# A change to a kernel

A Trainium2 kernel in Tile. Each change is traced through the code before it is run; then its result is given, and at the end why.

## The inputs

From the reference program:

~~~python
D_MODEL = 1024
BATCH = 1
SEQ = 2048
DEPTH = 1
GRID_W = 64
CTX_LEN = 256
ATTN_WIDTH = 512
N_HEADS = 8
N_KV_HEADS = 2
HEAD_DIM = ATTN_WIDTH // N_HEADS
KV_REP = N_HEADS // N_KV_HEADS
KV_WIDTH = N_KV_HEADS * HEAD_DIM
CONV_WIDTH = D_MODEL - ATTN_WIDTH
CONV_HEADS = 8
CONV_K = 3
MIX_WIDTH = ATTN_WIDTH + CONV_WIDTH
IN_COLS = ATTN_WIDTH + 2 * KV_WIDTH + 3 * CONV_WIDTH
ROPE_THETA = 10000.0
ROPE_AXIS_DIM = HEAD_DIM // 2
ROPE_FREQS = ROPE_AXIS_DIM // 2
Q_BLOCK = 128
N_GROUPS = 4
EXPERTS_PER_GROUP = 8
N_EXPERTS = N_GROUPS * EXPERTS_PER_GROUP
TOP_K = 2
D_EXPERT = 768
MOE_BLOCK = 128
N_MOD = 6
EPS = 1e-6
kernel_name = "hybrid_gqa_shortconv_hmoe_dit_block"
_drawn_inputs = setup_inputs
def setup_inputs(seed: int = 0) -> dict:
    key = jax.random.key(seed)
    ks = jax.random.split(key, 21)
    f32 = jnp.float32
    L, D = DEPTH, D_MODEL
    def nrm(k, shape, scale):
        return jax.random.normal(k, shape, f32) * scale
    return {
        "x": nrm(ks[0], (BATCH, SEQ, D), 1.0),
        "c": nrm(ks[1], (BATCH, D), 1.0),
        "ctx": nrm(ks[2], (BATCH, CTX_LEN, D), 1.0),
        "c_ctx": nrm(ks[3], (D,), 1.0),
        "w_mod": nrm(ks[4], (L, D, N_MOD * D), 0.5 * D ** -0.5),
        "b_mod": nrm(ks[5], (L, N_MOD * D), 0.02),
        "norm1_g": 1.0 + nrm(ks[6], (L, D), 0.02),
        "w_in": nrm(ks[7], (L, D, IN_COLS), D ** -0.5),
        "q_norm_g": 1.0 + nrm(ks[8], (L, HEAD_DIM), 0.02),
        "k_norm_g": 1.0 + nrm(ks[9], (L, HEAD_DIM), 0.02),
        "conv_w": nrm(ks[10], (L, CONV_K, CONV_WIDTH), CONV_K ** -0.5),
        "attn_out_g": 1.0 + nrm(ks[11], (L, ATTN_WIDTH), 0.02),
        "conv_out_g": 1.0 + nrm(ks[12], (L, CONV_WIDTH), 0.02),
        "w_out": nrm(ks[13], (L, MIX_WIDTH, D), MIX_WIDTH ** -0.5),
        "norm2_g": 1.0 + nrm(ks[14], (L, D), 0.02),
        "w_group": nrm(ks[15], (L, D, N_GROUPS), D ** -0.5),
        "w_router": nrm(ks[16], (L, D, N_EXPERTS), D ** -0.5),
        "w_gate": nrm(ks[17], (L, N_EXPERTS, D, D_EXPERT), D ** -0.5),
        "w_up": nrm(ks[18], (L, N_EXPERTS, D, D_EXPERT), D ** -0.5),
        "w_down": nrm(ks[19], (L, N_EXPERTS, D_EXPERT, D), D_EXPERT ** -0.5),
        "final_g": 1.0 + nrm(ks[20], (D,), 0.02),
    }
def setup_inputs(seed=0):
    import zlib
    import numpy as np
    out = dict(_drawn_inputs(seed))
    spreads = {}
    factors = {'ctx': 4.595,
     'norm1_g': 5.696,
     'q_norm_g': 8.0,
     'k_norm_g': 8.0,
     'attn_out_g': 8.0,
     'conv_out_g': 8.0,
     'norm2_g': 4.683,
     'final_g': 2.944}
    for name, (base, spread) in spreads.items():
        noise = np.random.default_rng([zlib.crc32(name.encode()), seed]).standard_normal(out[name].shape)
        drawn = base * np.exp(spread * noise) if base else spread * noise
        out[name] = __import__('jax').numpy.asarray(drawn.astype(out[name].dtype))
    for name, factor in factors.items():
        out[name] = (out[name] * factor).astype(out[name].dtype)
    return out
~~~

## The kernel

This version passes the check below. Parts that the changes do not touch are left out, as marked.

~~~python
from contextlib import ExitStack
import numpy as np
import concourse.bass as bass
import concourse.tile as tile
from concourse import mybir
from concourse._compat import with_exitstack
F32 = mybir.dt.float32
F32R = mybir.dt.float32r
F16 = mybir.dt.float16
BF = mybir.dt.bfloat16
I32 = mybir.dt.int32
AF = mybir.ActivationFunctionType
OP = mybir.AluOpType
AX = mybir.AxisListType
ET = mybir.EngineType
P = 128
D = 1024
S = 2048
CTX = 256
KT = D // P
NT = S // P
KEYS = CTX + S
HEADS = 8
KVH = 2
HD = 64
CONV = 512
NE = 32
NG = 4
DE = 768
FT = DE // P
EPS = 1e-6
# ... lines 32 to 39 stand in the diff
def tile_block(ctx: ExitStack, tc: tile.TileContext, x, c, ctxt, c_ctx, w_mod, b_mod, norm1_g, w_in,
               q_norm_g, k_norm_g, conv_w, attn_out_g, conv_out_g, w_out, norm2_g, w_group, w_router,
               w_gate, w_up, w_down, final_g, rope_c, rope_s, out, caps=CAPS, stop=None, dump=None):
    nc = tc.nc
    V, A, T, G = nc.vector, nc.scalar, nc.tensor, nc.gpsimd
    def bc(src, off, n, parts=P):
        return bass.AP(tensor=src.tensor, offset=src.offset + off, ap=[[0, parts], [1, n]])
    per = ctx.enter_context(tc.tile_pool(name="per", bufs=1))
# ... lines 48 to 53 stand in the diff
    h2d = dram.tile([ROWS, D], F32, name="h2d")
    lists = dram.tile([NE * S, 2], I32, name="lists")
    jp = per.tile([P, P], F32, name="jp")
    G.iota(jp, pattern=[[1, P]], base=0, channel_multiplier=-1, allow_small_or_imprecise_dtypes=True)
    ident = per.tile([P, P], F32, name="ident")
    V.tensor_scalar(ident, jp, 0.0, None, op0=OP.is_equal)
    upper = per.tile([P, P], BF, name="upper")
    V.tensor_scalar(upper, jp, 0.0, None, op0=OP.is_gt)
# ... lines 62 to 65 left out
    blk = per.tile([P, P], F32, name="blk")
# ... lines 67 to 70 left out
    G.iota(iota32, pattern=[[1, NE]], base=0, channel_multiplier=0, allow_small_or_imprecise_dtypes=True)
    tokid = per.tile([P, NT], I32, name="tokid")
    G.iota(tokid, pattern=[[P, NT]], base=0, channel_multiplier=1)
    mhalf = per.tile([P, 16], F32, name="mhalf")
    V.memset(mhalf, -0.5)
    e64 = per.tile([P, 1], F32, name="e64")
    V.memset(e64, HD * EPS)
    AB = per.tile([P, 2, 2, KT], F32, name="AB")
    cols = per.tile([P, 48], F32, name="cols")
# ... lines 80 to 82 left out
        V.tensor_scalar(var, ss, scale, EPS, op0=OP.mult, op1=OP.add)
# ... lines 84 to 86 left out
    with ExitStack() as st:
        p0 = st.enter_context(tc.tile_pool(name="m0", bufs=1))
        wm = st.enter_context(tc.tile_pool(name="wm", bufs=3))
        ps = st.enter_context(tc.tile_pool(name="mps", bufs=1, space=bass.MemoryType.PSUM))
# ... lines 91 to 123 left out
    def load_split(stage, wh, wl, src, k, n):
        s_ = stage.tile([P, n], F32, name="wst")
        nc.sync.dma_start(s_, src)
        A.copy(wh[:, k, :], s_)
        V.tensor_sub(wl[:, k, :], s_, wh[:, k, :].bitcast(F32))
# ... lines 129 to 131 left out
    kvp = kv.enter_context(tc.tile_pool(name="kv", bufs=1))
    k1T = kvp.tile([P, KVH, KEYS], F32R, name="k1T")
# ... lines 134 to 137 left out
    with ExitStack() as st:
        wp = st.enter_context(tc.tile_pool(name="qw", bufs=1))
        stg = st.enter_context(tc.tile_pool(name="qstg", bufs=2))
        xp = st.enter_context(tc.tile_pool(name="qx", bufs=3))
        sp = st.enter_context(tc.tile_pool(name="qs", bufs=2))
        hp = st.enter_context(tc.tile_pool(name="qh", bufs=2))
        qp = st.enter_context(tc.tile_pool(name="qq", bufs=2))
        pp = st.enter_context(tc.tile_pool(name="qps", bufs=1, space=bass.MemoryType.PSUM))
        NQ = 768
        wh = wp.tile([P, KT, NQ], F32R, name="wh")
        wl = wp.tile([P, KT, NQ], F32R, name="wl")
# ... lines 149 to 177 left out
                hf = sp.tile([P, CH], F32, name="hf")
# ... lines 179 to 204 left out
            pq = pp.tile([P, 512], F32, name="pq", bufs=2) if lat else None
# ... lines 206 to 212 left out
        def head_norm(pq, pk, tt, lat):
# ... lines 214 to 233 left out
                zr = qp.tile([P, 10, HD], F32, name="zr")
# ... lines 235 to 243 left out
            if lat:
                qs = qp.tile([P, 8, 2, HD], F32R, name="qs")
# ... lines 246 to 248 left out
        def stacks(ks, qs, tt, lat):
            kt = tt + 2 if lat else tt
            tp = pp.tile([P, 2, 2, P], F32, name="tq", bufs=2)
# ... lines 252 to 256 left out
            if lat:
                qt = qp.tile([P, 8, P], F32, name="qt", bufs=1)
                for hb in range(2):
                    tq = pp.tile([P, 4, P], F32, name="tq", bufs=2)
# ... lines 261 to 264 left out
        xs = norm_load(-1)
# ... lines 266 to 268 left out
        xs = norm_load(0)
        pend = None
        for ch in range(-1, NCH):
            hh, hl = hcur
            lat = ch >= 0
            for j in range(CH // P):
                tt = max(ch, 0) * 2 + j
                z = project(hh, hl, j, lat)
                nw = head_norm(*z, tt, lat)
                if j == 0 and ch + 1 < NCH:
                    hcur = norm_T(xs, ch + 1)
                    if ch + 2 < NCH:
                        xs = norm_load(ch + 2)
                if pend is not None:
                    stacks(*pend)
                pend = (*nw, tt, lat)
        stacks(*pend)
        vm = qp.tile([P, 1], F32, name="vm")
        V.tensor_reduce(vm, vmx, axis=AX.X, op=OP.max)
# ... lines 288 to 293 left out
        V.tensor_scalar(vm2.bitcast(I32), vm2.bitcast(I32), 0x7F800000, None, op0=OP.bitwise_and)
# ... lines 295 to 298 left out
        V.tensor_scalar(eps_l, pb, 1024.0, None, op0=OP.mult)
# ... lines 300 to 311 left out
    with ExitStack() as st:
        qp = st.enter_context(tc.tile_pool(name="aq", bufs=3))
        ep = st.enter_context(tc.tile_pool(name="ae", bufs=3))
        sm = st.enter_context(tc.tile_pool(name="asm", bufs=2))
        op_ = st.enter_context(tc.tile_pool(name="ao", bufs=1))
        mp = st.enter_context(tc.tile_pool(name="amod", bufs=1))
        wp = st.enter_context(tc.tile_pool(name="cw", bufs=1))
        hp = st.enter_context(tc.tile_pool(name="ch", bufs=2))
        cp = st.enter_context(tc.tile_pool(name="cc", bufs=1))
# ... lines 321 to 327 stand in the diff
            cq, h = u
            q1[u] = qp.tile([P, QC], F32R, name="q1")
            q2[u] = qp.tile([HD + 1, QC], F32R, name="q2")
            qs = slice(cq * QC, (cq + 1) * QC)
            nc.sync.dma_start(q1[u].bitcast(F32), qTd[:, h, qs])
            nc.sync.dma_start(q2[u][0:HD].bitcast(F32), qTd[0:HD, h, qs])
        def max_piece(u, j, i):
            h = u[1]
# ... lines 336 to 343 stand in the diff
            V.tensor_reduce(m, rowmax[u], axis=AX.X, op=OP.max, negate=True)
            tq = pp.tile([P, 512], F32, name="ms")
            T.transpose(tq[0:4, 0:P], m, ident)
            mr = sm.tile([4, P], F32R, name="mr")
            V.tensor_scalar(mr, tq[0:4, 0:P], LIFT, None, op0=OP.add)
            nc.sync.dma_start(q2[u][HD:HD + 1, :].rearrange("a (j s) -> a j s", j=4).bitcast(F32), mr.bitcast(F32))
        pring, oraw = {}, {}
        def scores(u, d):
            g = u[1] // 4
            pf = ep.tile([P, 2, QC], F32, name="pf", bufs=2)
            ph = ep.tile([P, 2, QC], F16, name="ph")
            pl = ep.tile([P, 2, QC], F16, name="pl")
            for i in range(2):
                k = 2 * d + i
                ks = slice(k * P, (k + 1) * P)
                p_ = pp.tile([P, QC], F32, name="st", bufs=2)
# ... lines 360 to 365 left out
        def values(u, d):
# ... lines 367 to 370 left out
            po = oraw[u]
# ... lines 372 to 385 left out
        def finish_q(cq, j):
# ... lines 387 to 396 left out
            V.scalar_tensor_tensor(var, ss, 1.0 / HD, l2, op0=OP.mult, op1=OP.add)
            r = sm.tile([P, HEADS], F32, name="orr")
            G.tensor_tensor(r, var, mhalf[:, :HEADS], op=OP.pow)
# ... lines 400 to 402 left out
        def finish_t(cq, j, on):
            qt = cq * 4 + j
            tq = pp.tile([P, 512], F32, name="ms")
            oT = op_.tile([P, 4, P], F32, name="oT", bufs=2)
            for k in range(4):
                T.transpose(tq[:, k * P:(k + 1) * P], on[:, 2 * k:2 * k + 2].rearrange("p h d -> p (h d)"), ident)
# ... lines 409 to 416 stand in the diff
            for half in range(2):
                wh = wp.tile([P, KT, 6 * P], F32R, name="cwh")
                wl = wp.tile([P, KT, 6 * P], F32R, name="cwl")
                for k in range(KT):
                    s_ = cp.tile([P, 3, 2 * P], F32, name="cst")
                    nc.sync.dma_start(s_, w_in[0, k * P:(k + 1) * P, 768:2304].rearrange(
                        "p (j t) -> p j t", j=3)[:, :, half * 256:half * 256 + 256])
                    sv = s_.rearrange("p j t -> p (j t)")
                    A.copy(wh[:, k, :], sv)
                    V.tensor_sub(wl[:, k, :], sv, wh[:, k, :].bitcast(F32))
                    if half and k % 2:
                        yield
                def load_h(ch):
                    hh = hp.tile([P, KT, CH], F32R, name="hh")
                    hl = hp.tile([P, KT, CH], F32R, name="hl")
                    nc.sync.dma_start(hh.rearrange("p k t -> p (k t)").bitcast(F32), hs[ch, 0])
# ... lines 433 to 455 stand in the diff
                for ch in range(NCH):
                    hh, hl = nxt
                    if ch + 1 < NCH:
                        nxt = load_h(ch + 1)
                    cur = []
                    for c2 in range(2):
                        ct = half * 2 + c2
                        vb = cp.tile([P, CH + 2], F32, name=f"vb{c2}", bufs=2)
                        gb = cp.tile([P, CH + 1], F32, name=f"gb{c2}", bufs=2)
                        if prev is None:
# ... lines 466 to 494 left out
                for c2 in range(2):
# ... lines 496 to 498 left out
                    ct = half * 2 + c2
                    y, y2 = finish(ct, ve, prev[c2][1][:, CH:CH + 1], 1, S - 1, 0)
                    norm(ct, y, y2, 1, S - 1, 0)
        def mod2():
            for i in range(8):
# ... lines 504 to 513 left out
                pb = pp.tile([P, 512], F32, name="ms")
                T.matmul(pb[0:1, :], ones_f[:, 0:1], a, start=True, stop=True)
                br = mp.tile([1, 512], F32, name="br")
                nc.sync.dma_start(br, b_mod[0:1, cs])
                V.tensor_add(br, br, pb[0:1, :])
                nc.sync.dma_start(modrow[0:1, i * 512:(i + 1) * 512], br)
        mg, cg = mod2(), conv_gen()
        NU = len(units)
        for u in units[:2]:
            load_q(u)
# ... lines 524 to 530 stand in the diff
        for n, u in enumerate(units):
            if n + 2 < NU:
                load_q(units[n + 2])
            nx = units[n + 1] if n + 1 < NU else None
# ... lines 535 to 546 stand in the diff
                        finish_unit(units[n - 1])
                        if units[n - 1][1] == HEADS - 1:
                            tail += [(units[n - 1][0], j) for j in range(4)]
                else:
                    values(u, d - 1)
# ... lines 552 to 557 stand in the diff
        finish_unit(units[-1])
        for j in range(4):
            finish_t(units[-1][0], j, finish_q(units[-1][0], j))
        for _ in cg:
            pass
        for _ in mg:
            pass
    kv.close()
    if stop == "conv":
        nc.sync.dma_start(dump, mixT[4:8].rearrange("a p s -> (a p) s"))
        return
# ... lines 569 to 588 stand in the diff
        mp = st.enter_context(tc.tile_pool(name="om", bufs=2))
# ... lines 590 to 644 stand in the diff
            for b in range(2):
                tq = pp.tile([P, 4, P], F32, name="tq", bufs=2)
                for k in range(4):
                    T.transpose(tq[:, k, :], h2[:, (b * 4 + k) * P:(b * 4 + k + 1) * P], ident)
                A.copy(hT[:, b * 4:b * 4 + 4], tq)
            pl = pp.tile([P, NG + NE], F32, name="pl")
            for k in range(KT):
                T.matmul(pl, hT[:, k, :], wr[:, k, :], start=(k == 0), stop=(k == KT - 1))
            L = sp.tile([P, NG + NE], F32, name="L")
            V.tensor_copy(L, pl)
            def softmax(src, n, tag):
# ... lines 656 to 662 left out
                p_ = sp.tile([P, n], F32, name=tag + "p")
# ... lines 664 to 678 left out
            gw, goh = first_max(gp, NG, "gm")
# ... lines 680 to 711 left out
            slot = sp.tile([P, NE], F32, name="slot")
            V.tensor_add(slot, pr, base_e)
            for i in range(2):
                jk = sp.tile([P, NE], F32, name=f"jk{i}")
                df = sp.tile([P, 1], F32, name=f"df{i}")
                V.scalar_tensor_tensor(jk, slot, 1.0, OH[i], op0=OP.mult, op1=OP.mult, accum_out=df)
                di = sp.tile([P, 1], I32, name=f"di{i}")
                V.tensor_copy(di, df)
                w_ = G.indirect_dma_start(out=lists[:, :], out_offset=bass.IndirectOffsetOnAxis(ap=di[:, :1], axis=0),
                                          in_=ent[i], in_offset=None)
                for o in lw[1:]:
# ... lines 723 to 738 stand in the diff
        T.matmul(pc[0:NE, 0:1], ohacc, ones_f[:, 0:1], start=True, stop=True)
        T.matmul(pc[:, 64:64 + NE], ones_f, ohacc, start=True, stop=True)
        G.iota(cn[:, 0:1], pattern=[[0, 1]], base=0, channel_multiplier=1, allow_small_or_imprecise_dtypes=True)
        V.tensor_copy(cn[:, 1:2], pc[0:NE, 0:1])
        keyc = rt.tile([NE, 1], F32, name="keyc")
        V.scalar_tensor_tensor(keyc, cn[:, 1:2], float(NE), cn[:, 0:1], op0=OP.mult, op1=OP.subtract)
        keyr = rt.tile([NE, NE], F32, name="keyr")
        V.scalar_tensor_tensor(keyr, pc[0:NE, 64:64 + NE], float(NE), iota32[0:NE, :], op0=OP.mult, op1=OP.subtract)
        gtm = rt.tile([NE, NE], F32, name="gtm")
        rank = rt.tile([NE, 1], F32, name="rank")
        V.tensor_scalar(gtm, keyr, keyc, None, op0=OP.is_gt)
        V.tensor_reduce(rank, gtm, axis=AX.X, op=OP.add)
# ... lines 751 to 757 left out
        V.scalar_tensor_tensor(jk, R, 1.0, capr, op0=OP.mult, op1=OP.mult, accum_out=capc)
        ovf = rt.tile([NE, 1], F32, name="ovf")
        V.tensor_sub(ovf, cn[:, 1:2], capc)
        V.tensor_scalar(ovf, ovf, 0.0, 127.0, op0=OP.max, op1=OP.add)
        nbi = rt.tile([NE, 1], I32, name="nbi")
        V.tensor_copy(nbi, ovf)
        V.tensor_scalar(nbi, nbi, 7, None, op0=OP.arith_shift_right)
# ... lines 765 to 768 left out
        pd = pp.tile([P, 512], F32, name="tq", bufs=2)
# ... lines 770 to 774 left out
        G.iota(iob, pattern=[[1, MAXBLK]], base=0, channel_multiplier=0, allow_small_or_imprecise_dtypes=True)
# ... lines 776 to 781 left out
        off2 = rt.tile([NE, MAXBLK], F32, name="off2")
        V.scalar_tensor_tensor(off2, off, capc, b2, op0=OP.add, op1=OP.mult)
        pe = pp.tile([P, 512], F32, name="tq", bufs=2)
        T.matmul(pe[0:1, 0:NE], cn[:, 0:1], R, start=True, stop=True)
        T.matmul(pe[0:1, 32:32 + MAXBLK], cn[:, 0:1], b2, start=True, stop=True)
        T.matmul(pe[0:1, 96:96 + MAXBLK], ones_f[0:NE, 0:1], off2, start=True, stop=True)
        T.matmul(pe[0:1, 160:161], ones_f[0:NE, 0:1], nb, start=True, stop=True)
        tab = rt.tile([1, 161], I32, name="tab")
        V.tensor_copy(tab, pe[0:1, 0:161])
    if stop == "route":
        nc.sync.dma_start(dump[0:S, :], acc[0:S, :])
# ... lines 793 to 805 stand in the diff
                n = min(P, C - o)
                t = ip.tile([P, 2], I32, name=f"il{i}")
                row = e * S + o if start is None else e * S + start + o
# ... lines 809 to 897 stand in the diff
        sp = st.enter_context(tc.tile_pool(name="fs", bufs=4))
        fg = wp.tile([P, D], F32, name="fg")
        nc.scalar.dma_start(fg, bc(final_g, 0, D))
        o2 = out.rearrange("b s d -> (b s) d")
        for tt in range(NT):
            xt = xp.tile([P, D], F32, name="xt")
            nc.sync.dma_start(xt, acc[tt * P:(tt + 1) * P, :])
            ss = sp.tile([P, 1], F32, name="ss")
            o = xp.tile([P, D], F32, name="o")
            A.activation(o, xt, AF.Square, accum_out=ss)
            r = rstd_of(sp, ss, 1, 1.0 / D, "nf")
# ... lines 909 to 921 left out
def kernel(**inputs):
# ... lines 923 to 926 left out
    for name in _INS:
        a = np.ascontiguousarray(inputs[name])
        arrays[f"in_{name}_dram"] = a
        args.append(nc.dram_tensor(f"in_{name}_dram", a.shape, mybir.dt.from_np(a.dtype), kind="ExternalInput").ap())
    for name, a in zip(("rope_c", "rope_s"), _rope_tables()):
        arrays[f"in_{name}_dram"] = a
        args.append(nc.dram_tensor(f"in_{name}_dram", a.shape, F32, kind="ExternalInput").ap())
    args.append(nc.dram_tensor("out_0_dram", (1, S, D), F32, kind="ExternalOutput").ap())
# ... lines 935 to 938 left out
~~~

## The check

Each version is built for the chip and then run in the instruction-level simulator with its race detector on. The run must end, and the outputs must be finite and agree with the reference within bounds. A version can fail by a data race, a semaphore race, a deadlock, NaN or inf, wrong values, a read of memory that it has not written, or a refusal by the build. The simulator fills memory that was never written with NaN and refuses most reads of bytes that still belong to an earlier tile. Tile gives a tile its slot at its first write; tiles of one tag take their slots in the order in which the code first writes them, while other ready work may be reordered; a deadlock over slots is found when the kernel is built. The race detector takes semaphore waits and drains, with what follows from them, as order. Queue order serves between TensorE's matmuls and transposes, except in the row-tile case below; on another engine it does not order a compute instruction's write after an earlier compute instruction's read, whatever the distance. It also counts as data races, when nothing orders them, two engines on one PSUM bank and 32-partition quadrant, reads included; two matmuls from different row tiles of one tiling mode into one bank and quadrant; and two Pool instructions in which different Q7 cores both read or both write the same 16 partitions, the cores being counted from each operand's start partition. A wait on an engine's compute instruction covers its earlier compute instructions. Most reads of SBUF or PSUM bytes last written under another tensor's name are refused, padding included.

## Change 1, to the kernel above

~~~diff
--- before.py
+++ after.py
@@ -32,8 +32,10 @@
 CH = 256
 NCH = S // CH
 LIFT = 8.0
-CAPS = [208, 192, 184, 176, 176, 168, 168, 160, 160, 160, 152, 152, 152, 152, 144, 144,
-        144, 144, 136, 136, 136, 136, 128, 128, 128, 128, 128, 128, 128, 128, 128, 128]
+CAPS = [208, 200, 176, 172, 168, 164, 160, 156, 152, 152, 148, 144, 140, 140, 136, 136, 132, 132] + [128] * 14
+PLAN = [r for i in range(14) for r in (i, 18 + i)] + [14, 15, 16, 17]
+WS, XS = 4096.0, 2.0 ** -8
+RS = WS * XS
 ROWS = S + P
 MAXBLK = 64
 @with_exitstack
@@ -48,6 +50,8 @@
     dram = ctx.enter_context(tc.tile_pool(name="dram", bufs=1, space=bass.MemoryType.DRAM))
     hs = dram.tile([NCH, 2, P, KT * CH], F32, name="hs")
     qTd = dram.tile([P, HEADS, S], F32, name="qTd")
+    cvss = dram.tile([CONV // HD, S], F32, name="cvss")
+    cvrs = dram.tile([CONV // HD, S], F32, name="cvrs")
     modrow = dram.tile([1, 4 * D], F32, name="modrow")
     mixT = dram.tile([KT, P, S], F32, name="mixT")
     acc = dram.tile([ROWS, D], F32, name="acc")
@@ -321,7 +325,7 @@
         pp = st.enter_context(tc.tile_pool(name="aps", bufs=1, space=bass.MemoryType.PSUM))
         QC = 512
         NKT = KEYS // P
-        PIECES = [(0, 512), (512, 512), (1024, 512), (1536, 512), (2048, 256)]
+        PIECES = [(0, 1024), (1024, 1024), (2048, 256)]
         units = [(cq, h) for cq in range(S // QC) for h in range(HEADS)]
         q1, q2, rowmax = {}, {}, {}
         def load_q(u):
@@ -336,8 +340,10 @@
             o, n = PIECES[i]
             if j == 0 and i == 0:
                 rowmax[u] = sm.tile([P, 4, len(PIECES)], F32, name="mx")
-            p_ = pp.tile([P, 512], F32, name="mxp", bufs=2)
-            T.matmul(p_[:, :n], q1[u][:, j * P:(j + 1) * P], k1T[:, h // 4, o:o + n], start=True, stop=True)
+            p_ = pp.tile([P, 1024], F32, name="mxp")
+            for b in range(0, n, 512):
+                w = min(512, n - b)
+                T.matmul(p_[:, b:b + w], q1[u][:, j * P:(j + 1) * P], k1T[:, h // 4, o + b:o + b + w], start=True, stop=True)
             V.tensor_reduce(rowmax[u][:, j, i:i + 1], p_[:, :n], axis=AX.X, op=OP.max)
         def max_done(u):
             m = sm.tile([P, 4], F32, name="m")
@@ -409,8 +415,6 @@
             for k in range(4):
                 A.activation(oT[:, k, :], tq[:, k * P:(k + 1) * P], AF.Copy, scale=cols[:, 24 + k:25 + k])
             nc.sync.dma_start(mixT[0:4, :, qt * P:(qt + 1) * P].rearrange("k p s -> p k s"), oT)
-        g8 = wp.tile([P, 4], F32, name="g8")
-        V.tensor_scalar(g8, cols[:, 28:32], 8.0, None, op0=OP.mult)
         NPC = 8
         def conv_gen():
             cnt = 0
@@ -433,23 +437,21 @@
                     nc.sync.dma_start(hl.rearrange("p k t -> p (k t)").bitcast(F32), hs[ch, 1])
                     return hh, hl
                 def finish(ct, vb, gb, n, t0, lo):
-                    t1 = cp.tile([P, CH], F32, name="t1")
+                    t1 = cp.tile([P, CH], F32, name="t1", bufs=2)
                     V.tensor_scalar(t1[:, :n], vb[:, 0:n], cols[:, 32 + ct:33 + ct], None, op0=OP.mult)
                     V.scalar_tensor_tensor(t1[:, :n], vb[:, 1:n + 1], cols[:, 36 + ct:37 + ct], t1[:, :n], op0=OP.mult, op1=OP.add)
                     V.scalar_tensor_tensor(t1[:, :n], vb[:, 2:n + 2], cols[:, 40 + ct:41 + ct], t1[:, :n], op0=OP.mult, op1=OP.add)
                     V.tensor_mul(t1[:, :n], t1[:, :n], gb[:, 0:n])
+                    nc.sync.dma_start(mixT[4 + ct, :, t0 + lo:t0 + n], t1[:, lo:n])
                     y2 = cp.tile([P, CH], F32, name="y2")
                     A.activation(y2[:, :n], t1[:, :n], AF.Square)
                     return t1, y2
                 def norm(ct, y, y2, n, t0, lo):
                     pq = pp.tile([P, 512], F32, name="ms")
-                    T.matmul(pq[:, :n], blk, y2[:, :n], start=True, stop=True)
-                    rt = cp.tile([P, CH], F32, name="rt")
-                    A.activation(rt[:, :n], pq[:, :n], AF.Sqrt, bias=e64)
-                    V.reciprocal(rt[:, :n], rt[:, :n])
-                    o = cp.tile([P, CH], F32, name="co", bufs=2)
-                    V.scalar_tensor_tensor(o[:, :n], y[:, :n], g8[:, ct:ct + 1], rt[:, :n], op0=OP.mult, op1=OP.mult)
-                    nc.sync.dma_start(mixT[4 + ct, :, t0 + lo:t0 + n], o[:, lo:n])
+                    T.matmul(pq[0:2, :n], blk[:, 0:P:HD], y2[:, :n], start=True, stop=True)
+                    sr = cp.tile([2, CH], F32, name="sr", bufs=2)
+                    A.copy(sr[:, :n], pq[0:2, :n])
+                    nc.sync.dma_start(cvss[2 * ct:2 * ct + 2, t0 + lo:t0 + n], sr[:, lo:n])
                 prev = None
                 nxt = load_h(0)
                 later = []
@@ -524,7 +526,7 @@
         work = [(j, i) for j in range(4) for i in range(len(PIECES))]
         for j, i in work:
             max_piece(units[0], j, i)
-            if i == 4:
+            for _ in range(2):
                 next(cg, None)
         max_done(units[0])
         tail = []
@@ -535,12 +537,11 @@
             todo = list(work) if nx else []
             for d in range(NKT // 2):
                 scores(u, d)
-                for _ in range(3):
-                    if todo:
-                        max_piece(nx, *todo.pop(0))
+                if todo:
+                    max_piece(nx, *todo.pop(0))
+                next(cg, None)
                 if d == 7 and nx:
                     max_done(nx)
-                next(cg, None)
                 if d == 0:
                     if n:
                         values(units[n - 1], NKT // 2 - 1)
@@ -552,6 +553,8 @@
                 if tail and d % 2 == 1:
                     c_, j_ = tail.pop(0)
                     finish_t(c_, j_, finish_q(c_, j_))
+                if d % 2 and todo:
+                    max_piece(nx, *todo.pop(0))
                 if d % 3 == 2:
                     next(mg, None)
         values(units[-1], NKT // 2 - 1)
@@ -569,20 +572,14 @@
     if stop == "attn":
         nc.sync.dma_start(dump, mixT[0:4].rearrange("a p s -> (a p) s"))
         return
-    late = ctx.enter_context(tc.tile_pool(name="late", bufs=1))
-    bcm = late.tile([P, 4, D], F32, name="bcm")
-    for i in range(4):
-        nc.scalar.dma_start(bcm[:, i], bass.AP(tensor=modrow.tensor, offset=modrow.offset + i * D, ap=[[0, P], [1, D]]))
-    with tc.tile_pool(name="g2p", bufs=1) as g2p:
-        g2 = g2p.tile([P, D], F32, name="g2")
-        nc.scalar.dma_start(g2, bc(norm2_g, 0, D))
-        V.scalar_tensor_tensor(bcm[:, 2], bcm[:, 2], 1.0, g2, op0=OP.add, op1=OP.mult)
     GT1, SH2, SC2, GT2 = 0, 1, 2, 3
     rt = ctx.enter_context(tc.tile_pool(name="rt", bufs=1))
     ohacc = rt.tile([P, NE], F32, name="ohacc")
     V.memset(ohacc, 0.0)
     base_e = rt.tile([P, NE], F32, name="base_e")
     V.tensor_scalar(base_e, iota32, float(S), None, op0=OP.mult)
+    gt2r = rt.tile([P, D], F32, name="gt2r")
+    gt2c = rt.tile([P, KT], F32, name="gt2c")
     with ExitStack() as st:
         wp = st.enter_context(tc.tile_pool(name="ow", bufs=1))
         stg = st.enter_context(tc.tile_pool(name="ostg", bufs=2))
@@ -590,55 +587,79 @@
         xp = st.enter_context(tc.tile_pool(name="ox", bufs=2))
         sp = st.enter_context(tc.tile_pool(name="os", bufs=2))
         pp = st.enter_context(tc.tile_pool(name="ops", bufs=1, space=bass.MemoryType.PSUM))
+        cs_ = sp.tile([P, P], F32, name="cs_", bufs=1)
+        nc.sync.dma_start(cs_, cvss.rearrange("h (a b) -> (h a) b", b=P))
+        A.activation(cs_, cs_, AF.Sqrt, bias=e64)
+        V.reciprocal(cs_, cs_)
+        V.tensor_scalar(cs_, cs_, 8.0, None, op0=OP.mult)
+        nc.sync.dma_start(cvrs.rearrange("h (a b) -> (h a) b", b=P), cs_)
+        bcm = wp.tile([P, 3, D], F32, name="bcm")
+        woh = wp.tile([P, KT, D], F32R, name="woh")
+        wol = wp.tile([P, KT, D], F32R, name="wol")
+        def load_mix(tt):
+            ts = slice(tt * P, (tt + 1) * P)
+            mf = mp.tile([P, KT, P], F32, name="mf")
+            nc.sync.dma_start(mf, mixT[:, :, ts].rearrange("k p s -> p k s"))
+            rb = mp.tile([P, 4, P], F32, name="rb")
+            for i in range(2):
+                nc.sync.dma_start(rb[i * HD:(i + 1) * HD], bass.AP(
+                    tensor=cvrs.tensor, offset=cvrs.offset + i * S + tt * P, ap=[[0, HD], [2 * S, 4], [1, P]]))
+            return mf, rb
+        def split_mix(mf, rb):
+            for k in range(4):
+                V.scalar_tensor_tensor(mf[:, 4 + k], mf[:, 4 + k], cols[:, 28 + k:29 + k], rb[:, k], op0=OP.mult, op1=OP.mult)
+            mh = mp.tile([P, KT, P], F32R, name="mh")
+            ml = mp.tile([P, KT, P], F32R, name="ml")
+            A.copy(mh, mf)
+            V.tensor_sub(ml, mf, mh.bitcast(F32))
+            return mh, ml
+        mixes = {0: load_mix(0), 1: load_mix(1)}
+        for i in range(3):
+            nc.scalar.dma_start(bcm[:, i], bass.AP(tensor=modrow.tensor, offset=modrow.offset + i * D, ap=[[0, P], [1, D]]))
+        nc.scalar.dma_start(gt2r, bass.AP(tensor=modrow.tensor, offset=modrow.offset + 3 * D, ap=[[0, P], [1, D]]))
+        nc.scalar.dma_start(gt2c, bass.AP(tensor=modrow.tensor, offset=modrow.offset + 3 * D, ap=[[1, P], [P, KT]]))
+        for k in range(KT):
+            load_split(stg, woh, wol, w_out[0, k * P:(k + 1) * P, :], k, D)
+            if k == 2:
+                sp_ = split_mix(*mixes[0])
+        g2 = sp.tile([P, D], F32, name="g2", bufs=1)
+        nc.scalar.dma_start(g2, bc(norm2_g, 0, D))
+        V.scalar_tensor_tensor(bcm[:, 2], bcm[:, 2], 1.0, g2, op0=OP.add, op1=OP.mult)
+        V.tensor_scalar(gt2r, gt2r, 1.0 / RS, None, op0=OP.mult)
+        V.tensor_scalar(gt2c, gt2c, 1.0 / RS, None, op0=OP.mult)
         pre = wp.tile([P, 4, P, 2], I32, name="pre")
-        V.memset(pre, 0)
+        G.memset(pre, 0)
         G.iota(pre[:, :, :, 0], pattern=[[0, 4], [1, P]], base=S, channel_multiplier=0)
         lw = [nc.scalar.dma_start(lists.rearrange("(p r) c -> p (r c)", p=P), pre.rearrange("p a b c -> p (a b c)"))]
         zr = wp.tile([P, D], F32, name="zr")
-        V.memset(zr, 0.0)
+        G.memset(zr, 0.0)
         nc.scalar.dma_start(acc[S:ROWS, :], zr)
         nc.scalar.dma_start(h2d[S:ROWS, :], zr)
         wr = wp.tile([P, KT, NG + NE], F32, name="wr")
         nc.scalar.dma_start(wr[:, :, 0:NG], w_group[0].rearrange("(k p) n -> p k n", p=P))
         nc.scalar.dma_start(wr[:, :, NG:], w_router[0].rearrange("(k p) n -> p k n", p=P))
-        woh = wp.tile([P, KT, D], F32R, name="woh")
-        wol = wp.tile([P, KT, D], F32R, name="wol")
-        def load_mix(ch):
-            mf = mp.tile([P, KT, CH], F32, name="mf")
-            nc.sync.dma_start(mf, mixT[:, :, ch * CH:(ch + 1) * CH].rearrange("k p s -> p k s"))
-            mh = mp.tile([P, KT, CH], F32R, name="mh")
-            ml = mp.tile([P, KT, CH], F32R, name="ml")
-            for q in range(4):
-                qs = slice(2 * q, 2 * q + 2)
-                A.copy(mh[:, qs], mf[:, qs])
-                V.tensor_sub(ml[:, qs], mf[:, qs], mh[:, qs].bitcast(F32))
-            return mh, ml
-        cur = load_mix(0)
-        for k in range(KT):
-            load_split(stg, woh, wol, w_out[0, k * P:(k + 1) * P, :], k, D)
-        def proj(mh, ml, j, tt):
-            tk = slice(j * P, (j + 1) * P)
+        def proj(mh, ml, tt):
             xt = xp.tile([P, D], F32, name="xt")
             nc.sync.dma_start(xt, x2[tt * P:(tt + 1) * P, :])
             po = [pp.tile([P, 512], F32, name=f"po{n}", bufs=2) for n in range(2)]
             for k in range(KT):
                 for i, (m_, w_) in enumerate(((mh, woh), (mh, wol), (ml, woh))):
                     for n in range(2):
-                        T.matmul(po[n], m_[:, k, tk], w_[:, k, n * 512:(n + 1) * 512],
+                        T.matmul(po[n], m_[:, k], w_[:, k, n * 512:(n + 1) * 512],
                                  start=(k == 0 and i == 0), stop=(k == KT - 1 and i == 2))
             xn = xp.tile([P, D], F32, name="xn")
             for n in range(2):
                 cs = slice(n * 512, (n + 1) * 512)
                 V.tensor_mul(xn[:, cs], po[n], bcm[:, GT1, cs])
             V.tensor_add(xn, xn, xt)
-            nc.scalar.dma_start(acc[tt * P:(tt + 1) * P, :], xn)
+            nc.sync.dma_start(acc[tt * P:(tt + 1) * P, :], xn)
             ss = sp.tile([P, 1], F32, name="ss")
             h2 = xp.tile([P, D], F32, name="h2")
             A.activation(h2, xn, AF.Square, accum_out=ss)
             r = rstd_of(sp, ss, 1, 1.0 / D, "n2")
             V.scalar_tensor_tensor(h2, xn, r, bcm[:, SC2], op0=OP.mult, op1=OP.mult)
             V.tensor_add(h2, h2, bcm[:, SH2])
-            nc.scalar.dma_start(h2d[tt * P:(tt + 1) * P, :], h2)
+            nc.sync.dma_start(h2d[tt * P:(tt + 1) * P, :], h2)
             return h2
         def route(h2, tt):
             hT = xp.tile([P, KT, P], F32, name="hT")
@@ -723,16 +744,16 @@
                     tc.declare_no_dep(w_.ins, o.ins, reason="every entry has its own row")
                 lw.append(w_)
         pend = None
-        for ch in range(NCH):
-            mh, ml = cur
-            if ch + 1 < NCH:
-                cur = load_mix(ch + 1)
-            for j in range(2):
-                tt = ch * 2 + j
-                h2 = proj(mh, ml, j, tt)
-                if pend is not None:
-                    route(*pend)
-                pend = (h2, tt)
+        for tt in range(NT):
+            cur = sp_
+            if tt + 2 < NT:
+                mixes[tt + 2] = load_mix(tt + 2)
+            h2 = proj(*cur, tt)
+            if tt + 1 < NT:
+                sp_ = split_mix(*mixes.pop(tt + 1))
+            if pend is not None:
+                route(*pend)
+            pend = (h2, tt)
         route(*pend)
         cn = rt.tile([NE, 2], F32, name="cn")
         pc = pp.tile([P, 512], F32, name="tq", bufs=2)
@@ -793,13 +814,62 @@
         nc.sync.dma_start(dump[S:2 * S, :], h2d[0:S, :])
         return
     with ExitStack() as st:
-        wp = st.enter_context(tc.tile_pool(name="ew", bufs=2))
+        rp = st.enter_context(tc.tile_pool(name="er", bufs=4))
+        wp = st.enter_context(tc.tile_pool(name="ew", bufs=4))
         ip = st.enter_context(tc.tile_pool(name="ei", bufs=3))
-        xp = st.enter_context(tc.tile_pool(name="ex", bufs=2))
-        sp = st.enter_context(tc.tile_pool(name="es", bufs=1))
-        yp = st.enter_context(tc.tile_pool(name="ey", bufs=2))
+        xp = st.enter_context(tc.tile_pool(name="ex", bufs=1))
+        sp = st.enter_context(tc.tile_pool(name="es", bufs=2))
         pp = st.enter_context(tc.tile_pool(name="eps", bufs=1, space=bass.MemoryType.PSUM))
         CM = max(max(caps), P)
+        HE = DE // 2
+        PW = KT * HE
+        def piece_src(e, i):
+            if i < 4:
+                src = (w_gate, w_up)[i % 2][0, bass.ds(e, 1)].rearrange("a (k p) n -> p (a k) n", p=P)
+                return src[:, :, (i // 2) * HE:(i // 2 + 1) * HE], KT, HE
+            src = w_down[0, bass.ds(e, 1)].rearrange("a (k p) n -> p (a k) n", p=P)
+            return src[:, :, (i - 4) * 512:(i - 3) * 512], FT, 512
+        class Stream:
+            def __init__(self, es):
+                self.todo = [(e, i) for e in es for i in range(6)]
+                self.raw, self.ready, self.nload, self.nsplit, self.part = {}, {}, 0, 0, 0
+                self.used = 0
+            def load(self):
+                while self.nload < len(self.todo) and self.nload < self.nsplit + 4:
+                    e, i = self.todo[self.nload]
+                    src, k, n = piece_src(e, i)
+                    t = rp.tile([P, PW], F32, name="raw")
+                    nc.sync.dma_start(t.rearrange("p (k n) -> p k n", k=k), src)
+                    self.raw[self.nload] = (t, k, n)
+                    self.nload += 1
+            def step(self):
+                q = self.nsplit
+                if q >= len(self.todo) or q >= self.used + 4:
+                    return False
+                self.load()
+                t, k, n = self.raw[q]
+                if self.part == 0:
+                    self.ready[q] = (wp.tile([P, PW], F32R, name="whi"), wp.tile([P, PW], F16, name="wlo"))
+                hi, lo = self.ready[q]
+                sl = slice(self.part * PW // 3, (self.part + 1) * PW // 3)
+                A.activation(hi[:, sl], t[:, sl], AF.Copy, scale=WS)
+                V.scalar_tensor_tensor(lo[:, sl], t[:, sl], WS, hi[:, sl].bitcast(F32), op0=OP.mult, op1=OP.subtract)
+                self.part += 1
+                if self.part == 3:
+                    self.part = 0
+                    del self.raw[q]
+                    self.nsplit += 1
+                    self.load()
+                return True
+            def get(self, q):
+                while self.nsplit <= q:
+                    assert self.step()
+                hi, lo = self.ready[q]
+                k, n = (KT, HE) if q % 6 < 4 else (FT, 512)
+                return [t.rearrange("p (k n) -> p k n", k=k) for t in (hi, lo)]
+            def done(self, q):
+                del self.ready[q]
+                self.used = q + 1
         def load_list(e, C, start=None):
             il = []
             for i, o in enumerate(range(0, C, P)):
@@ -809,89 +879,188 @@
                 nc.sync.dma_start(t[:n, :], lists[bass.ds(row, n), :])
                 il.append((t, o, n))
             return il
-        def load_w(e):
-            w = []
-            for i, (src, kt, n) in enumerate(((w_gate, KT, DE), (w_up, KT, DE), (w_down, FT, D))):
-                t = wp.tile([P, kt, n], F32, name=f"w{i}")
-                nc.sync.dma_start(t, src[0, bass.ds(e, 1)].rearrange("a (k p) n -> p (a k) n", p=P))
-                w.append(t)
-            return w
         def gather(il):
             xg = []
             for i, (t, o, n) in enumerate(il):
-                g_ = xp.tile([P, D], F32, name=f"xg{i}", bufs=1)
+                g_ = xp.tile([P, D], F32, name=f"xg{i}", bufs=2 - i)
                 G.indirect_dma_start(out=g_[:n, :], out_offset=None, in_=h2d[:, :],
                                      in_offset=bass.IndirectOffsetOnAxis(ap=t[:n, 0:1], axis=0))
                 xg.append(g_)
             return xg
         def transposes(il, xg, C):
-            xT = xp.tile([P, KT, CM], F32, name="xT")
+            xT = xp.tile([P, KT, 2 * CM], F32R, name="xT")
+            x16 = xp.tile([P, KT, CM], F16, name="x16")
             for (t, o, n), g_ in zip(il, xg):
                 for b in range(2):
+                    bs = slice(b * 4, b * 4 + 4)
                     tq = pp.tile([P, 4, P], F32, name="tq", bufs=2)
                     for k in range(4):
                         T.transpose(tq[:, k, :n], g_[:n, (b * 4 + k) * P:(b * 4 + k + 1) * P], ident[:n, :n])
-                    (A.copy if b else V.tensor_copy)(xT[:, b * 4:b * 4 + 4, o:o + n], tq[:, :, :n])
-            return xT
-        def gate_up(xT, w, C):
-            aT = xp.tile([P, FT, CM], F32, name="aT", bufs=1)
-            for f in range(FT):
-                fs = slice(f * P, (f + 1) * P)
-                pg = pp.tile([P, CM], F32, name="pg", bufs=2)
-                pu = pp.tile([P, CM], F32, name="pu", bufs=2)
-                for w_, p_ in ((w[0], pg), (w[1], pu)):
-                    for k in range(KT):
-                        T.matmul(p_[:, :C], w_[:, k, fs], xT[:, k, :C], start=(k == 0), stop=(k == KT - 1))
-                sg = yp.tile([P, CM], F32, name="sg", bufs=1)
-                A.activation(sg[:, :C], pg[:, :C], AF.Silu)
-                V.tensor_mul(aT[:, f, :C], pu[:, :C], sg[:, :C])
-            return aT
-        def down(aT, w, C):
-            yT = sp.tile([P, KT, CM], F32, name="yT")
-            for d in range(KT):
-                py = pp.tile([P, CM], F32, name="pg", bufs=2)
-                for f in range(FT):
-                    T.matmul(py[:, :C], w[2][:, f, d * P:(d + 1) * P], aT[:, f, :C], start=(f == 0), stop=(f == FT - 1))
-                (A.copy if d % 2 else V.tensor_copy)(yT[:, d, :C], py[:, :C])
+                    hi = xT[:, bs, o:o + n]
+                    A.activation(hi, tq[:, :, :n], AF.Copy, scale=XS)
+                    V.scalar_tensor_tensor(xT[:, bs, C + o:C + o + n], tq[:, :, :n], XS, hi.bitcast(F32), op0=OP.mult, op1=OP.subtract)
+                    G.tensor_copy(x16[:, bs, o:o + n], hi.bitcast(F32))
+            return xT, x16
+        def wide_gate_up(xs, ws, q0, C):
+            xT, x16 = xs
+            aT = xp.tile([P, FT, 2 * CM], F32R, name="aT")
+            a16 = xp.tile([P, FT, CM], F16, name="a16")
+            for hf in range(2):
+                gw, uw = ws.get(q0 + 2 * hf), ws.get(q0 + 2 * hf + 1)
+                for f3 in range(3):
+                    f = hf * 3 + f3
+                    fs = slice(f3 * P, (f3 + 1) * P)
+                    ps = []
+                    for (wh, wl), tag in ((gw, "pg"), (uw, "pu")):
+                        p_ = pp.tile([P, 512], F32, name=tag, bufs=2)
+                        for k in range(KT):
+                            T.matmul(p_[:, :2 * C], wh[:, k, fs], xT[:, k, :2 * C], start=(k == 0), stop=False, skip_group_check=True)
+                        for k in range(KT):
+                            T.matmul(p_[:, :C], wl[:, k, fs], x16[:, k, :C], start=False, stop=(k == KT - 1), skip_group_check=True)
+                        ps.append(p_)
+                    t = []
+                    for i, p_ in enumerate(ps):
+                        a = sp.tile([P, CM], F32, name=f"t{i}")
+                        A.copy(a[:, :C], p_[:, C:2 * C])
+                        V.tensor_add(a[:, :C], a[:, :C], p_[:, :C])
+                        t.append(a)
+                    A.activation(t[0][:, :C], t[0][:, :C], AF.Silu, scale=1.0 / RS)
+                    V.scalar_tensor_tensor(t[1][:, :C], t[1][:, :C], XS / RS, t[0][:, :C], op0=OP.mult, op1=OP.mult)
+                    hi = aT[:, f, 0:C]
+                    A.copy(hi, t[1][:, :C])
+                    V.tensor_sub(aT[:, f, C:2 * C], t[1][:, :C], hi.bitcast(F32))
+                    G.tensor_copy(a16[:, f, :C], hi.bitcast(F32))
+                    for _ in range(2):
+                        ws.step()
+                ws.done(q0 + 2 * hf)
+                ws.done(q0 + 2 * hf + 1)
+            return aT, a16
+        def wide_down(as_, ws, q0, C):
+            aT, a16 = as_
+            yT = xp.tile([P, KT, CM], F32, name="yT")
+            for b in range(2):
+                wh, wl = ws.get(q0 + 4 + b)
+                for d4 in range(4):
+                    d = b * 4 + d4
+                    ds_ = slice(d4 * P, (d4 + 1) * P)
+                    py = pp.tile([P, 512], F32, name=("pg", "pu")[d % 2], bufs=2)
+                    for f in range(FT):
+                        T.matmul(py[:, :2 * C], wh[:, f, ds_], aT[:, f, :2 * C], start=(f == 0), stop=False, skip_group_check=True)
+                    for f in range(FT):
+                        T.matmul(py[:, :C], wl[:, f, ds_], a16[:, f, :C], start=False, stop=(f == FT - 1), skip_group_check=True)
+                    t = sp.tile([P, CM], F32, name="t2")
+                    A.activation(t[:, :C], py[:, C:2 * C], AF.Copy, scale=gt2c[:, d:d + 1])
+                    V.scalar_tensor_tensor(yT[:, d, :C], py[:, :C], gt2c[:, d:d + 1], t[:, :C], op0=OP.mult, op1=OP.add)
+                    if d % 2:
+                        ws.step()
+                ws.done(q0 + 4 + b)
             return yT
-        def combine(il, yT):
-            for i, (t, o, n) in enumerate(il):
-                y = yp.tile([P, D], F32, name=f"y{i}", bufs=1)
+        def scatter(t, n, y):
+            G.indirect_dma_start(out=acc[:, :], out_offset=bass.IndirectOffsetOnAxis(ap=t[:n, 0:1], axis=0),
+                                 in_=y[:n, :], in_offset=None, compute_op=OP.add)
+        def wide_out(il, yT):
+            for t, o, n in il:
+                y = sp.tile([P, D], F32, name="y")
                 for b in range(2):
                     tq = pp.tile([P, 4, P], F32, name="ty", bufs=2)
                     for k in range(4):
                         T.transpose(tq[:n, k, :], yT[:, b * 4 + k, o:o + n], ident)
-                    V.scalar_tensor_tensor(y[:n, b * 512:(b + 1) * 512], tq[:n].rearrange("p k s -> p (k s)"),
-                                           t[:n, 1:2].bitcast(F32), bcm[:n, GT2, b * 512:(b + 1) * 512],
-                                           op0=OP.mult, op1=OP.mult)
-                G.indirect_dma_start(out=acc[:, :], out_offset=bass.IndirectOffsetOnAxis(ap=t[:n, 0:1], axis=0),
-                                     in_=y[:n, :], in_offset=None, compute_op=OP.add)
-        lists_r, ws, xgs = {}, {}, {}
-        def fetch(r):
-            e = nc.sync.value_load(tab[0:1, r:r + 1], min_val=0, max_val=NE - 1)
-            lists_r[r] = load_list(e, caps[r])
-            xgs[r] = gather(lists_r[r])
-            ws[r] = load_w(e)
+                    A.activation(y[:n, b * 512:(b + 1) * 512], tq[:n].rearrange("p k s -> p (k s)"), AF.Copy,
+                                 scale=t[:n, 1:2].bitcast(F32))
+                scatter(t, n, y)
+        def block_gate_up(xs, ws, q0, between):
+            xT, x16 = xs
+            aT = xp.tile([P, FT, 2 * CM], F32R, name="aT")
+            a16 = xp.tile([P, FT, CM], F16, name="a16")
+            def turn(hf, a):
+                tq = pp.tile([P, 4, P], F32, name="ty", bufs=2)
+                for f3 in range(3):
+                    T.transpose(tq[:, f3, :], a[:, f3 * P:(f3 + 1) * P], ident)
+                fs = slice(hf * 3, hf * 3 + 3)
+                hi = aT[:, fs, 0:P]
+                A.copy(hi, tq[:, 0:3])
+                V.tensor_sub(aT[:, fs, P:2 * P], tq[:, 0:3], hi.bitcast(F32))
+                G.tensor_copy(a16[:, fs, 0:P], hi.bitcast(F32))
+            acts = []
+            for hf in range(2):
+                ps = []
+                for i, tag in enumerate(("pg", "pu")):
+                    q = q0 + 2 * hf + i
+                    wh, wl = ws.get(q)
+                    p_ = pp.tile([P, 512], F32, name=tag, bufs=2)
+                    for k in range(KT):
+                        T.matmul(p_[:, :HE], xT[:, k, 0:P], wh[:, k], start=(k == 0), stop=False)
+                        T.matmul(p_[:, :HE], xT[:, k, P:2 * P], wh[:, k], start=False, stop=False)
+                        if k == 3:
+                            ws.step()
+                    for k in range(KT):
+                        T.matmul(p_[:, :HE], x16[:, k, 0:P], wl[:, k], start=False, stop=(k == KT - 1))
+                    ws.step()
+                    ws.step()
+                    ws.done(q)
+                    ps.append(p_)
+                sg = sp.tile([P, HE], F32, name="sg")
+                A.activation(sg, ps[0][:, :HE], AF.Silu, scale=1.0 / RS)
+                V.scalar_tensor_tensor(sg, ps[1][:, :HE], XS / RS, sg, op0=OP.mult, op1=OP.mult)
+                acts.append(sg)
+                if hf:
+                    turn(0, acts[0])
+            nx = between()
+            turn(1, acts[1])
+            return (aT, a16), nx
+        def block_down(il, as_, ws, q0):
+            aT, a16 = as_
+            (t, o, n), = il
+            y = sp.tile([P, D], F32, name="y")
+            for b in range(2):
+                wh, wl = ws.get(q0 + 4 + b)
+                py = pp.tile([P, 512], F32, name=("pg", "pu")[b], bufs=2)
+                for f in range(FT):
+                    T.matmul(py, aT[:, f, 0:P], wh[:, f], start=(f == 0), stop=False)
+                    T.matmul(py, aT[:, f, P:2 * P], wh[:, f], start=False, stop=False)
+                    if f % 3 == 2:
+                        ws.step()
+                for f in range(FT):
+                    T.matmul(py, a16[:, f, 0:P], wl[:, f], start=False, stop=(f == FT - 1))
+                ws.step()
+                V.scalar_tensor_tensor(y[:, b * 512:(b + 1) * 512], py, t[:, 1:2].bitcast(F32),
+                                       gt2r[:, b * 512:(b + 1) * 512], op0=OP.mult, op1=OP.mult)
+                ws.done(q0 + 4 + b)
+            scatter(t, n, y)
+        es = [nc.sync.value_load(tab[0:1, r:r + 1], min_val=0, max_val=NE - 1) for r in PLAN]
+        ws = Stream(es)
+        lst, xgs = {}, {}
+        def fetch(i):
+            if i < NE:
+                lst[i] = load_list(es[i], caps[PLAN[i]])
+                xgs[i] = gather(lst[i])
+        def prepare(i):
+            return transposes(lst[i], xgs.pop(i), caps[PLAN[i]]) if i < NE else None
         fetch(0)
-        xT = transposes(lists_r[0], xgs[0], caps[0])
-        for r in range(NE):
-            C = caps[r]
-            if r + 1 < NE:
-                fetch(r + 1)
-            aT = gate_up(xT, ws[r], C)
-            if r + 1 < NE:
-                xT = transposes(lists_r[r + 1], xgs[r + 1], caps[r + 1])
-            yT = down(aT, ws[r], C)
-            combine(lists_r[r], yT)
+        ws.load()
+        xs = prepare(0)
+        late = []
+        for i, r in enumerate(PLAN):
+            C, q0 = caps[r], 6 * i
+            fetch(i + 1)
+            if C > P:
+                as_ = wide_gate_up(xs, ws, q0, C)
+                xs = prepare(i + 1)
+                yT = wide_down(as_, ws, q0, C)
+                wide_out(lst[i], yT)
+            else:
+                as_, xs = block_gate_up(xs, ws, q0, lambda: prepare(i + 1))
+                block_down(lst[i], as_, ws, q0)
         engines = [ET.SP, ET.DVE, ET.PE, ET.Activation, ET.Pool]
         nblk = nc.values_load(tab[0:1, 160:161], min_val=0, max_val=MAXBLK, engines=engines)
         with tc.For_i(0, nblk, 1) as i:
             e = nc.sync.value_load(tab[0:1, bass.ds(i + 32, 1)], min_val=0, max_val=NE - 1)
             s0 = nc.sync.value_load(tab[0:1, bass.ds(i + 96, 1)], min_val=0, max_val=S - P)
             il = load_list(e, P, start=s0)
-            w = load_w(e)
-            xT = transposes(il, gather(il), P)
-            combine(il, down(gate_up(xT, w, P), w, P))
+            ws = Stream([e])
+            xs = transposes(il, gather(il), P)
+            as_, _ = block_gate_up(xs, ws, 0, lambda: None)
+            block_down(il, as_, ws, 0)
     with ExitStack() as st:
         wp = st.enter_context(tc.tile_pool(name="fw", bufs=1))
         xp = st.enter_context(tc.tile_pool(name="fx", bufs=4))
~~~

### Trace

1. Hunks in order.
- Constants: new `CAPS`, `PLAN`, `WS`, `XS`, `RS`.
- DRAM tiles `cvss`, `cvrs`, [8, 2048].
- `PIECES` goes from five pieces to three; `mxp` becomes one [P, 1024] PSUM tile.
- `g8` removed; `finish` stores raw `t1` (bufs=2) to `mixT`; `norm` writes two rows of sums through `sr` to `cvss`.
- Attention loops: new placement of `max_piece` and `next(cg, None)`.
- Pool `late` removed; `gt2r`, `gt2c` in `rt`; `cs_`, `bcm` [P, 3, D], `load_mix`/`split_mix` per token tile (tags `mf`, `rb`, `mh`, `ml`, pool `om`, bufs=2); memsets move to Pool; stores move to the sync queue.
- Expert phase: pools `er`, `ew` at bufs=4, class `Stream`, wide and block paths, PSUM tags `tq`, `ty`, `pg`, `pu`, all `value_load` calls hoisted.

2. Are all 12 pieces issued before `max_done(nx)`? `NKT // 2` = 9. The top of each trip pops one piece; odd `d` pops a second at the bottom. After d=0: 1; d=1: 3; d=3: 6; d=5: 9; d=6: 10. At d=7 the top pop makes 11, then `if d == 7 and nx: max_done(nx)` runs. The twelfth pop, `if d % 2 and todo: max_piece(nx, *todo.pop(0))`, stands later in the same trip.

3. `work` runs j outer, i inner, so the twelfth item is (3, 2). It writes `rowmax[u][:, 3, 2:3]`. `V.tensor_reduce(m, rowmax[u], axis=AX.X, op=OP.max, negate=True)` reads the whole [P, 4, 3] tile, column 11 included, and is traced before that write. The old loop popped three per trip, so its 20 pieces were out by d=6. The order of write and read is now reversed for every unit after the first.

4. What does column 11 hold at that read? Tag `mx` has two slots. Unit 0 runs all of `work` before `max_done(units[0])` and is complete. Unit 1's tile takes the second slot at its first write; column 11 has no writer under that tile. Pool `asm` opens after the projection pools `qw` to `qq` have closed, so the bytes probably belong to an earlier tile, and the read is refused; if never touched they are NaN and still unwritten. From unit 2 the column still belongs to the tile of unit n−2. The faulty read comes at n=0, d=7, on every schedule. A build refusal would come sooner, so the remaining steps look for one.

5. Attention PSUM. `mxp` was two slots of one bank and is now one slot of 4 KiB: two banks either way. Each matmul writes `b:b + w` with w ≤ 512 at b = 0 or 512, inside one bank, which meets the one-bank rule of the Trainium skill, "PSUM — Partial Sum Buffer". For n=256 the reduce reads `p_[:, :256]`, just written.

6. Convolution. `blk[:, 0:P:HD]` selects columns 0 and 64, giving two output partitions; `sr` copies `pq[0:2, :n]`. The lines that build `blk` and call `finish` in the loop are left out. The `cvss` store uses the range `t0 + lo:t0 + n` that the old `mixT` store used, so it covers the same tokens. The closing call has n=1, t0=S−1: the `cvss` store moves one element per row. The old code computed y·8g/sqrt(ss + 64·EPS); `cs_` forms 8/sqrt(ss + e64), and `split_mix` multiplies by `cols[:, 28 + k]`: the same product. `rb[i * HD:(i + 1) * HD]` reads row 2k+i at offset `i * S + tt * P` with step `2 * S`, matching rows `2 * ct:2 * ct + 2`. Both SBUF inputs of that instruction start at partition 0.

7. Do the `mf` slots lock? `mf` 0 and 1 load first. At tt=0, `load_mix(2)` needs slot 0, whose readers sit in `split_mix(*mixes[0])`, traced at `k == 2` before the loop. At tt=7, `load_mix(9)` needs the slot of tile 7, split at tt=6. At tt=13, `load_mix(15)` is the last. `mh` for tt+1 is written after `proj(*cur, tt)` with two slots. No writer waits on a later reader.

8. `gt2c` loads with `ap=[[1, P], [P, KT]]`: element (p, k) = modrow[3D + 128k + p], the right layout for `gt2c[:, d:d + 1]`. Its last source dimension is strided, 1024 four-byte descriptors, far below the 65,535 limit in the Trainium skill, "DMA: Bandwidth & Descriptors", which calls this form slow and does not forbid it. How the builder treats it is not printed. `GT2` no longer indexes the three-row `bcm`; the changed lines use 0, 1, 2.

9. Expert SBUF, bytes per partition, PW = 3072, CM = 208. `raw` 4 × 12288 = 49152. `whi` 49152, `wlo` 24576. `xg0` 8192, `xg1` 4096. `xT` 13312, `x16` 3328, `aT` 9984, `a16` 2496, `yT` 6656. Pool `es`, two slots each: `t0`, `t1`, `t2` 4992, `y` 8192, `sg` 3072. Sum 187200. `gt2r` adds 4096, giving 191296. About 208 KiB (212992) is usable, leaving some 21 KiB for `per`, `ei` and the rest of `rt`, whose printed tiles are small. Whether the `For_i` body reuses the tag slots is not shown. PSUM: `tq`, `ty`, `pg`, `pu` at two banks each make 8, exactly full.

10. `Stream`. `get(q)` asserts `step()`, which fails when `nsplit >= used + 4`. Expert 0: `get(0)`, `get(1)` with used=0; six steps then split pieces 2 and 3; `done(0)`, `done(1)` set used=2; six more split 4 and 5. `get(q0 + 4)` finds them ready. Each `get(q)` has q ≤ used+1, so the assert holds. Piece q+4 is allocated only after `done(q)`, which follows its matmuls, so four `whi` slots suffice. `raw` holds at most `nsplit` to `nsplit + 3`.

11. One-slot tiles. `prepare(i + 1)` rewrites `xT` after the gate/up matmuls of expert i, in both paths. `xg1` is filled by `fetch(i + 1)` after `prepare(i)` consumed it. `il0` has three slots and at most two live lists. In `block_gate_up`, `pg`, `pu` and `sg` each have two live tiles at most.

12. Operands. 2·C ≤ 416 fits a bank. In the wide path the fp16 matmuls with `start=False` add on columns `:C`, whose bits the same group's first matmul set. `G.tensor_copy` reads SBUF only. Each VectorE instruction has at most one PSUM tensor input. ScalarE and VectorE reads of one `tq` tile are serialised by Tile's bank tracking. Scales: the product carries WS·XS = RS, `XS / RS` restores XS on the activation, and `gt2c`, `gt2r` carry 1/RS. Thirty-two hoisted `value_load` results live on SP together; the Trainium skill does not say how many registers exist, so this stays an open build risk.

13. Weighing. No printed line forces a build refusal; the register count, the strided `gt2c` source and the loop's space remain possible only. The fault of steps 2 to 4 is certain on every schedule and lies in the attention phase, ahead of all output and expert code. The forecast is that the reduce in `max_done` for unit 1 is stopped for reading `rowmax[:, 3, 2]`, which that tile has not yet written.

Verdict before the run: it reads memory that it has not written, or goes out of bounds (chance of passing: 2 in 100).

### Result

The version read memory that it had not written, or went out of bounds.

~~~text
RuntimeError: Attempt to read data for sbuf tensor mx_3195 (id: 499) accessed memory that's potentially conflicting with
  - wl_233 (line 152, id: 38)
~~~

## Trying a fix

Steps 2 to 4 found this fault. `mx_3195` is the `rowmax` tile, read by the `max_done` reduce while column 11 has no writer; those bytes still belong to `wl_233`. The repair must trace the twelfth `max_piece` before `max_done(nx)`, keeping the new pace of the pieces.

~~~diff
--- before.py
+++ after.py
@@ -541,6 +541,4 @@
                     max_piece(nx, *todo.pop(0))
                 next(cg, None)
-                if d == 7 and nx:
-                    max_done(nx)
                 if d == 0:
                     if n:
@@ -556,4 +554,6 @@
                 if d % 2 and todo:
                     max_piece(nx, *todo.pop(0))
+                if d == 7 and nx:
+                    max_done(nx)
                 if d % 3 == 2:
                     next(mg, None)
~~~

The trip at d=7 now pops pieces eleven and twelve before the reduce, so all 12 columns are written, and the d=8 trip still separates it from the next unit's scores. The shared `ms` slot only sees a short tile in a later place. The remaining risk is a fault that the first one hid: the 32 hoisted `value_load` results, the expert phase's space, or its numerics. None shows in printed lines, so a pass is more likely than not. Chance of passing: 73 in 100.

The patched version passed the check.

The pass confirms that with all 12 pieces traced ahead of `max_done(nx)` the refusal is gone; the patched version was not run on a chip. The patch cures the fault and keeps the pace of the pieces. It gives up some lead: at d=7 the reduce and the row's DMA are now traced after `values` and any `finish_t`, with one trip left before the next unit's scores.

## Why change 1 failed

The deciding rule comes from the check: most reads of SBUF or PSUM bytes last written under another tensor's name are refused, and this reduce's read was. Before the change, three pops per trip had issued all 20 pieces by d=6, so the reduce at d=7 read a complete tile.

A chip could give wrong values too (not run): for block j=3, `m` would miss keys 2048 to 2303 and take in a stale value. The lines of `scores` that use this shift are left out; overflow of the F16 `ph` is possible where the row's maximum lies in those keys and the stale value is lower.

The trace in hindsight. Step 2 decided it by counting the pops, step 3 named the missing column, and step 4's guess that the bytes belonged to a closed projection pool is confirmed by the run.

Step 1 overstates with "all `value_load` calls hoisted": the two in the `For_i` body stay there, and only the 32 of `PLAN` are hoisted.

The failure came at run time and the patched version differs only in where `max_done(nx)` stands, so the build doubts are settled: the 32 hoisted `value_load` results (step 12), the strided `gt2c` source (step 8) and the space of the `For_i` body (step 9). Step 6 rested on left-out lines for `blk` and the calls of `finish`; the patched version bears it out in the simulator. The trace named no second fault, and none showed.

To carry over. When a change alters how many work items are popped per loop trip while their consumer stays at a fixed trip, count the pops up to the consumer's exact position within that trip and compare with the length of the list.
